# A change to a kernel

A Trainium2 kernel in raw Bass. Each change is traced through the code before it is run; then its result is given, and at the end why.

## The inputs

From the reference program:

~~~python
D_MODEL = 1024
BATCH = 1
SEQ = 512
DEPTH = 2
CTX_LEN = 256
GRID_W = 64
HEAD_DIM = 64
A_HEADS = 8
A_KV_HEADS = 2
A_WINDOW = 128
A_BLOCK = 128
B_HEADS = 8
NA_ROWS = 8
NA_COLS = 16
C_CH = 512
C_KSIZE = 31
M_HEADS = 4
M_DIM = 128
M_CHUNK = 128
N_BRANCH = 4
BRANCH_W = 512
N_EXPERTS = 16
EXPERT_FF = 1024
CAPACITY_FACTOR = 2
ROPE_BASE = 10000.0
LN_EPS = 1e-6
NEG_INF = -1e30
PROJ_SIZES = (A_HEADS * HEAD_DIM, A_KV_HEADS * HEAD_DIM, A_KV_HEADS * HEAD_DIM,
              B_HEADS * HEAD_DIM, B_HEADS * HEAD_DIM, B_HEADS * HEAD_DIM,
              2 * C_CH,
              M_HEADS * M_DIM, M_HEADS * M_DIM, M_HEADS * M_DIM, M_HEADS * M_DIM, 4 * M_HEADS)
PROJ_W = sum(PROJ_SIZES)
kernel_name = 'hybrid_dit_parallel_mixers_ec_moe'
_drawn_inputs = setup_inputs
def setup_inputs(seed: int = 0) -> dict:
    key = jax.random.key(seed)
    ks = jax.random.split(key, 40)
    f32 = jnp.float32
    D = D_MODEL
    beta = (8.0 * DEPTH) ** -0.25
    nrm = lambda k, shape, s: jax.random.normal(k, shape, f32) * s
    f_bias = jnp.linspace(3.0, 6.0, M_HEADS, dtype=f32)[None, :]
    mlstm_gate_b = jnp.concatenate([nrm(ks[10], (DEPTH, M_HEADS), 0.1), f_bias + nrm(ks[11], (DEPTH, M_HEADS), 0.1),
                                    nrm(ks[12], (DEPTH, M_HEADS), 0.1), f_bias + nrm(ks[13], (DEPTH, M_HEADS), 0.1)], axis=-1)
    return {
        'x': nrm(ks[0], (BATCH, SEQ, D), 1.0),
        'c': nrm(ks[1], (BATCH, D), 1.0),
        'ctx': nrm(ks[2], (BATCH, CTX_LEN, D), 1.0),
        'c_ctx': nrm(ks[3], (D,), 1.0),
        'w_mod': nrm(ks[4], (DEPTH, D, 6 * D), 0.5 * D ** -0.5),
        'b_mod': nrm(ks[5], (DEPTH, 6 * D), 0.02),
        'w_in': nrm(ks[6], (DEPTH, D, PROJ_W), D ** -0.5),
        'attn_sink': nrm(ks[7], (DEPTH, A_HEADS), 0.5),
        'na_rpb': nrm(ks[8], (DEPTH, B_HEADS, 2 * NA_ROWS - 1, 2 * NA_COLS - 1), 0.1),
        'conv_w': nrm(ks[9], (DEPTH, C_KSIZE, C_CH), C_KSIZE ** -0.5),
        'conv_b': nrm(ks[14], (DEPTH, C_CH), 0.02),
        'conv_ln_g': 1.0 + nrm(ks[15], (DEPTH, C_CH), 0.02),
        'conv_ln_b': nrm(ks[16], (DEPTH, C_CH), 0.02),
        'mlstm_gate_b': mlstm_gate_b,
        'w_branch': nrm(ks[17], (DEPTH, N_BRANCH, BRANCH_W, D), beta * BRANCH_W ** -0.5),
        'w_gate': nrm(ks[18], (DEPTH, D, N_BRANCH * D), D ** -0.5),
        'b_gate': nrm(ks[19], (DEPTH, N_BRANCH * D), 0.02),
        'w_out': nrm(ks[20], (DEPTH, D, D), beta * D ** -0.5),
        'ln1_g': 1.0 + nrm(ks[21], (DEPTH, D), 0.02),
        'ln1_b': nrm(ks[22], (DEPTH, D), 0.02),
        'w_router': nrm(ks[23], (DEPTH, D, N_EXPERTS), D ** -0.5),
        'w_exp_gate': nrm(ks[24], (DEPTH, N_EXPERTS, D, EXPERT_FF), D ** -0.5),
        'w_exp_up': nrm(ks[25], (DEPTH, N_EXPERTS, D, EXPERT_FF), D ** -0.5),
        'w_exp_down': nrm(ks[26], (DEPTH, N_EXPERTS, EXPERT_FF, D), beta * EXPERT_FF ** -0.5),
        'ln2_g': 1.0 + nrm(ks[27], (DEPTH, D), 0.02),
        'ln2_b': nrm(ks[28], (DEPTH, D), 0.02),
    }
def setup_inputs(seed=0):
    import zlib
    import numpy as np
    out = dict(_drawn_inputs(seed))
    spreads = {}
    factors = {'attn_sink': 64.0,
     'na_rpb': 64.0,
     'conv_b': 8.0,
     'conv_ln_g': 24.61,
     'conv_ln_b': 24.16,
     'b_gate': 8.0}
    for name, (base, spread) in spreads.items():
        noise = np.random.default_rng([zlib.crc32(name.encode()), seed]).standard_normal(out[name].shape)
        drawn = base * np.exp(spread * noise) if base else spread * noise
        out[name] = __import__('jax').numpy.asarray(drawn.astype(out[name].dtype))
    for name, factor in factors.items():
        out[name] = (out[name] * factor).astype(out[name].dtype)
    return out
~~~

## The kernel

This version passes the check below. Parts that the changes do not touch are left out, as marked.

~~~python
import concourse.bass as bass
from concourse import mybir
from contextlib import ExitStack, contextmanager
import numpy as np
P = 128
D = 1024
KD = D // P
DEPTH = 2
LAT, CTX = 512, 256
TOK = LAT + CTX
TL, TC = LAT // P, CTX // P
NT = TL + TC
# ... lines 13 to 15 left out
MH = 4
MU = 2 * MH
KS = 31
HALO = KS // 2
BW = 512
FB = BW // P
NBR = 4
E = 16
CAPL, CAPC = 2 * LAT // E, 2 * CTX // E
CAP = CAPL + CAPC
# ... lines 26 to 32 left out
NPROB, NSOFT, NTURN = 3, 5, 3
WB = 2048
QC = WB // KD
# ... lines 36 to 38 left out
AREA = 23072
MV = P + 1
MOD_BLOCKS = 6 * D // QC
MOD_FIRST = 8
IN_BLOCKS = 22
EXP_BLOCKS = 12
# ... lines 45 to 53 stand in the diff
S_CONV, S_AB, S_D, S_O, S_MERGE = 0, 4, 14, 20, 22
ROPE_AT = (12, 15, 17, 19, 25, 28)
# ... lines 56 to 61 left out
    before = sum(g < b for g in G_SPLITS)
# ... lines 63 to 69 left out
def ring_plan(l):
    def pair(g, i):
        return [("mod", layer, 2 * p + b) for layer, p in MOD_GROUPS[g][i:i + 1] for b in range(2)] if l == 0 else []
# ... lines 73 to 85 stand in the diff
    for g in (4, 5):
# ... lines 87 to 93 stand in the diff
ORD = [{key: FIRST[l] + i for i, key in enumerate(PLAN[l])} for l in range(DEPTH)]
def split_block(l, q):
# ... lines 96 to 102 stand in the diff
e_yH e_yL e_comb var std conv_sig conv_cent conv_var conv_std conv_normed m_abs m_log m_exps m_gate
p_var p_std z_gate r_cent r_exp e_sil q_var q_std conv_part ab_part d_part ab_out d_out
merge_part out_part ya_out ya_in yc_out yc_in conv_tapped x1_out x1_in pt_in0 pt_in1
""".split()
# ... lines 107 to 114 left out
    return sum(outs for _, _, _, outs in half_steps(l)[:i])
# ... lines 116 to 131 left out
        self.eng, self.sem, self.n, self.at = eng, sem, 0, None
# ... lines 133 to 140 left out
        self.sem, self.before, self.now = sem, 0, 0
    def by(self, k):
        self.now += k * Signal.turns
        return self.sem, k
    def at(self, v):
        return self.sem, v + self.before
    def next_layer(self):
        self.before, self.now = self.before + self.now, 0
# ... lines 149 to 162 left out
    def by(self, b, j):
        return (self.ring_used, 1) if self.place[b, j] is None else self.early.by(1)
# ... lines 165 to 167 left out
def build(nc, A, out):
# ... lines 169 to 173 left out
    with ctx:
# ... lines 175 to 180 left out
        def S(name, l=None):
            assert (name in LAYER_SIGNALS) == (l is not None), name
            return sems[name]
        mod_d = nc.dram_tensor("mod_d", (DEPTH, 2, 6 * D), f32, kind="Internal").ap()
# ... lines 185 to 191 left out
        hx = ctx.enter_context(nc.sbuf_tensor("hx", [P, 2 * KD * TOK], f32r))
# ... lines 193 to 196 left out
        modc = sb("modc", [P, 4, KD, 2])
# ... lines 198 to 201 left out
        ps = ctx.enter_context(nc.psum_tensor("ps", [P, 8, 512], f32))
        psf = ps[:, :, :].rearrange("p b n -> p (b n)")
        ident, ones, upper, lower = (consts[:, i * P:(i + 1) * P] for i in range(4))
# ... lines 205 to 207 left out
        def cut(t, at, *shape):
            n = int(np.prod(shape))
            assert at + n <= t.shape[1], (at, n, t.shape)
            v = t[:, at:at + n]
            if len(shape) == 2:
                v = v.rearrange("p (a b) -> p a b", a=shape[0])
            if len(shape) == 3:
                v = v.rearrange("p (a b c) -> p a b c", a=shape[0], b=shape[1])
            return v, at + n
# ... lines 217 to 219 left out
        ys, work = area[:, 0:NBR * FB * TOK], area[:, NBR * FB * TOK:AREA]
        WORK = AREA - NBR * FB * TOK
        h_hi, h_lo, _ = parts_of(hx, 0, KD, TOK)
        xn_hi, xn_lo, _ = parts_of(hx, 0, NT, D)
# ... lines 224 to 233 stand in the diff
                if runs and runs[-1][0] == layer:
                    runs[-1][3] += 1
                else:
                    runs.append([layer, p, i, 1])
            return runs
        xall, o = cut(ys, 0, NT, D)
        xhat, _ = cut(ys, o, NT, D)
        htmp, _ = cut(work, 0, 2, KD, P)
# ... lines 242 to 245 left out
        vB, _ = cut(ys, 2 * FB * TOK, NT, BW)
# ... lines 247 to 260 left out
        hD, _ = cut(ys, 0, NT, BW)
# ... lines 262 to 267 left out
        lf_c, _ = cut(mcols, o2, NT, MU)
# ... lines 269 to 278 left out
        m_row, _ = cut(work, oD, 3, P)
        sig_o, _ = cut(work, oG, 2, QC)
        zT, _ = cut(work, WORK - KD * TOK, KD, TOK)
# ... lines 282 to 288 left out
        h2t, _ = cut(work, 0, 2, KD, P)
        wr, _ = cut(work, 2 * D, KD, E)
# ... lines 291 to 300 left out
        xgT, _ = cut(ys, 0, KD, E, CAP)
        acc, o = cut(work, 0, NT, D)
        pair, o = cut(work, o, 2, TOK)
# ... lines 304 to 316 left out
        rows2, _ = cut(ys, NT * D, 4, D)
# ... lines 318 to 348 left out
        class Split:
# ... lines 350 to 354 left out
            def mixers_to(self, l, end):
                key = "split" + self.which
                for q in range(state.get((key, l), 0), min(end, MIX_SPLITS)):
                    n = split_block(l, q)
                    if self.which == "hi":
                        self.eng.wait_ge(ring_in[n % RING], 16 * (n // RING + 1))
                        if q >= 2:
                            self.eng.wait_ge(ring_used, split_block(l, q - 2) + 1)
                        nc.scalar.activation(part[:, q % 2, 0, :], raw[:, n % RING, :], ACT.Copy).then_inc(S("split_h"), 1)
                    else:
                        self.eng.wait_ge(S("split_h"), l * (MIX_SPLITS + EXP_BLOCKS * E) + q + 1)
                        self.tt.tensor_tensor(part[:, q % 2, 1, :], raw[:, n % RING, :],
                                              part[:, q % 2, 0, :].bitcast(f32), ALU.subtract).then_inc(S("split_p"), 1)
                    state[key, l] = q + 1
# ... lines 369 to 372 left out
            def leave(self):
                self.eng.drain().then_inc(stage, 1)
                self.k += 1
                self.eng.wait_ge(stage, 4 * self.k)
        state = {}
        def layer(l):
            @block.sync
            def _(sp):
                n = FIRST[l]
                p0, v0, g0 = l * MIX_SPLITS, l * NV * E, l * NG * E
# ... lines 383 to 392 left out
                def load(src, k, cols):
                    nonlocal n
                    slot_free(n)
                    dst = raw[:, n % RING, :]
                    if k:
                        dst = dst.rearrange("p (k n) -> p k n", k=k)
                        src = src[:, cols:cols + WB // k].rearrange("(k p) n -> p k n", p=P)
                    sp.dma_start(dst, src).then_inc(ring_in[n % RING], 16)
                    n += 1
# ... lines 402 to 417 left out
                with sp.Fori(0, E // 2) as i:
                    for j in range(2 * EXP_BLOCKS):
# ... lines 420 to 423 left out
                        else:
                            sp.wait_ge(S("split_v"), i * 2 * NV + (v0 + RING + before + 1))
# ... lines 426 to 431 left out
            def _(pool):
                st = state.setdefault("pool", Stages(pool))
                load = nc.gpsimd.dma_start
                split = Split(pool, "lo")
# ... lines 436 to 439 left out
                for dst, name in ((consts[:, :], "consts"), (s2T[:, :, :], "cT"), (iotas[:, :], "iotas"))[:3 if l == 0 else 0]:
                    load(dst, A[name]).then_inc(S("const_in"), 16)
                full = tiles_out(l)
                def load_mod_bias(g):
                    if g:
                        pool.wait_ge(*S("mod_moved", 0).at(g))
                    for layer, p, i, n in mod_runs(g):
                        src = A["b_mod"][layer:layer + 1, 4 * P * p:4 * P * (p + n)].rearrange("o (q c n) -> c o q n", q=n, c=4)
                        for c in range(4):
                            load(mod_tiles(g)[32 * c:32 * c + 2, 1, i * P:(i + n) * P].rearrange("s (q n) -> s q n", q=n),
                                 src[c].to_broadcast([2, n, P])).then_inc(*S("modb_in", 0).by(16))
                def store_mod(g):
                    pool.wait_ge(*S("mod_moved", 0).at(g + 1))
                    for layer, p, i, n in mod_runs(g):
                        dst = mod_d[layer, :, 4 * P * p:4 * P * (p + n)].rearrange("s (q c n) -> c s q n", q=n, c=4)
                        for c in range(4):
                            load(dst[c], mod_tiles(g)[32 * c:32 * c + 2, 0, i * P:(i + n) * P].rearrange("s (q n) -> s q n", q=n)
# ... lines 457 to 505 stand in the diff
                def load_bias(i):
                    _, hh, n = head_pairs(l)[withbias[i]]
                    o = (LAT // GRID_W - 1 - 2 * n) * GRID_W
# ... lines 509 to 514 stand in the diff
                st.leave()
# ... lines 516 to 529 stand in the diff
                        pool.wait_ge(*S("m_wrow", l).at(io + 1))
                        nc.gpsimd.tensor_tensor(m_qw[:, io % 2, :, :], m_qw[:, io % 2, :, :], y_v[3][:, :, ch * P:(ch + 1) * P],
# ... lines 532 to 541 stand in the diff
                st.leave()
                for v, src in enumerate((mod_d[l, 0:1, 2 * D:3 * D], mod_d[l, 1:2, 2 * D:3 * D],
                                         A["ln1_g"][l:l + 1, :], A["ln1_b"][l:l + 1, :])):
                    load(rows1[:, v, :], src.to_broadcast([P, D])).then_inc(*S("rows1_in", l).by(16))
                load(wr, A["w_router"][l].rearrange("(k p) e -> p k e", p=P)).then_inc(*S("router_in", l).by(16))
                for t in range(full + 1):
                    if t < full:
                        if t >= 2:
                            pool.wait_ge(*S("x1_out", l).at(16 * (t - 1)))
                        load(xt[:, t % 2, :], x_tile(l, t)).then_inc(*S(f"pt_in{t % 2}", l).by(16))
                    if t:
                        pool.wait_ge(*S("xn", l).at(t))
                        load(x1_d[t - 1], xt[:, (t - 1) % 2, :]).then_inc(*S("x1_out", l).by(16))
                pool.wait_ge(*S("x1_out", l).at(16 * full))
                st.leave()
                nc.gpsimd.memset(acc, 0.0).then_inc(*S("acc_zero", l).by(1))
                if l == 0:
                    load_mod_bias(4)
                pool.wait_ge(*S("slots", l).at(1))
                for v, row in enumerate((slotR, affR)):
                    load(slot_d[l, v, :, 0:full * P], row[0:E, 0:full * P]).then_inc(*S("slots_out", l).by(16))
                pool.wait_ge(*S("slots_out", l).at(32))
                st.leave()
                if l == 0:
# ... lines 566 to 572 stand in the diff
                with turns(pool, E // 2) as i:
                    for j in range(2):
# ... lines 575 to 577 left out
                        nc.gpsimd.tensor_copy(xg_hi, src).then_inc(*S("xg", l).by(1))
                        pool.drain()
                        nc.gpsimd.tensor_tensor(xg_lo, src, xg_hi.bitcast(f32), ALU.subtract
                                                ).then_inc(*S("xg", l).by(1))
                        pool.wait_ge(*S("e_put", l).at(i * 2 + j + 1))
                        for v in range(2):
                            load(pair[0:CAPL, v, 0:LAT], slot_d[l, v, bass.ds(e, 1), 0:LAT].to_broadcast([CAPL, LAT])
                                 ).then_inc(*S("pair_in", l).by(16))
                            if full == NT:
                                load(pair[CAPL:CAP, v, LAT:TOK],
                                     slot_d[l, v, bass.ds(e, 1), LAT:TOK].to_broadcast([CAPC, CTX])
                                     ).then_inc(*S("pair_in", l).by(16))
# ... lines 590 to 594 left out
                pool.wait_ge(*S("xg", l).at(2 * E))
                for v, src in enumerate((mod_d[l, 0:1, 5 * D:6 * D], mod_d[l, 1:2, 5 * D:6 * D],
                                         A["ln2_g"][l:l + 1, :], A["ln2_b"][l:l + 1, :])):
                    load(rows2[:, v, :], src.to_broadcast([P, D])).then_inc(*S("rows2_in", l).by(16))
                for t in range(full):
                    load(x2v[:, t, :], x1_d[t]).then_inc(*S("x1_in", l).by(16))
                st.leave()
                for t in range(full):
                    pool.wait_ge(*S("x2", l).at(t + 1))
                    dst = x_d[t] if l < DEPTH - 1 else out[0, t * P:(t + 1) * P, :]
                    load(dst, x2v[:, t, :]).then_inc(*S("x_out", l).by(16))
# ... lines 606 to 609 left out
            def _(pe):
# ... lines 611 to 617 left out
                p0, v0, g0 = l * MIX_SPLITS, l * NV * E, l * NG * E
# ... lines 619 to 644 left out
                def mod_pair(g, i):
                    if g and i == 0:
                        pe.wait_ge(*S("mod_moved", 0).at(min(g, 4)))
                    ws = [take(), take()]
                    for k in range(KD):
                        for c in range(4):
                            last = mm(ps[32 * c:32 * c + 2, MOD_BANKS[g], i * P:(i + 1) * P], s2T[:, k, :],
# ... lines 652 to 657 stand in the diff
                        passes(psf[0:2, c * QC:(c + 1) * QC], [(s2T[:, k, :], w[:, k, :]) for k in range(KD)]).then_inc(ring_used, 1)
                    pe.wait_ge(*S("mod_row", l).at(MOD_FIRST // 2))
                    for v in range(2):
                        for k in range(KD):
                            o = (v * KD + k) * 2
# ... lines 663 to 668 stand in the diff
                        pe.wait_ge(*S("h_tmp", l).at(t - 1))
                    for k in range(KD):
                        last = nc.tensor.transpose(psf[:, t % 2 * D + k * P:t % 2 * D + (k + 1) * P],
                                                   xhat[:, t, k * P:(k + 1) * P], ident)
                    last.then_inc(*S("xhat_T", l).by(1))
# ... lines 674 to 705 left out
                def rope(j):
# ... lines 707 to 711 left out
                    src = y_v[0][:, j, 0:LAT] if j < FB else kA[:, j - FB, 0:LAT]
                    mm(ps[:, 6, :], rot, src, start=True, stop=True).then_inc(*S("rope_rot", l).by(1))
# ... lines 714 to 720 stand in the diff
                    u, b0, nb = gs[w]
# ... lines 722 to 773 left out
                def conv_square(j):
                    if j == 0:
                        pe.wait_ge(*S("conv_cent", l).at(FB))
                    pe.wait_ge(*S("conv_sq", l).at(j + 1))
                    for a, b, bk in cuts:
                        last = mm(ps[:, 6 + bk, 0:b - a], ones, csq[:, j % 2, a:b], start=j == 0, stop=j == FB - 1)
# ... lines 780 to 786 stand in the diff
                mm(ps[:, 1, 0:NT * MU], ones, lf_c[:, :, :], start=True, stop=True).then_inc(*S("m_cum", l).by(1))
                pe.wait_ge(*S("m_u", l).at(1))
                nr = NT * MU
                nc.tensor.transpose(ps[0:nr, 2, 0:P], u_c[:, :, :].rearrange("p t m -> p (t m)"), ident).then_inc(*S("m_uT", l).by(1))
# ... lines 791 to 846 left out
                def turn_o(g):
# ... lines 848 to 851 left out
                    for b in range(2):
                        last = nc.tensor.transpose(ps[:, 2 + g % 2, b * P:(b + 1) * P],
# ... lines 854 to 861 stand in the diff
                        if g >= 2:
                            pe.wait_ge(*S("o_gated", l).at(g - 1))
                        last = token_major(ps[:, g % 2, 0:QC], w, 0, QC, t)
# ... lines 865 to 873 stand in the diff
                for it in range(2 * NBR):
# ... lines 875 to 897 left out
                for t in range(full + 2):
# ... lines 899 to 913 left out
                    if t >= 2:
                        pe.wait_ge(*S("h2_tmp", l).at(t - 1))
                        if t == 2:
                            pe.wait_ge(*S("router_in", l).at(16))
# ... lines 918 to 920 left out
                if l == 0:
                    mod_pair(4, 0)
                    mod_pair(4, 1)
                pe.wait_ge(*S("r_aff", l).at(1))
                for t in range(full):
                    last = nc.tensor.transpose(psf[0:E, 2 * 512 + t * P:2 * 512 + (t + 1) * P], aff[:, t, :], ident)
                last.then_inc(*S("r_affT", l).by(1))
# ... lines 928 to 934 stand in the diff
                    last = nc.tensor.transpose(ps[:, 4, t * E:(t + 1) * E], slotR[0:E, t * P:(t + 1) * P], ident[0:E, 0:E])
# ... lines 936 to 964 left out
                with turns(pe, E // 2) as i:
                    for j in range(2):
                        pe.wait_ge(*S("xg", l).at(i * 4 + 2 * j + 2))
# ... lines 968 to 1002 left out
            def _(act):
# ... lines 1004 to 1006 left out
                split = Split(act, "hi")
# ... lines 1008 to 1026 left out
                for u in range(NT):
                    if l == 0:
                        split.mixers_to(l, max(u - 3, 0))
                    act.wait_ge(*S("xhat_T", l).at(u + 1))
                    if u >= 2:
                        act.wait_ge(*S("h_done", l).at(u - 1))
                    modulate(htmp[:, u % 2, :, :], u, u % 2 * D, 0, S("h_tmp", l))
                    act.wait_ge(*S("h_tmp", l).at(u + 1))
                    fn(h_hi[:, :, u * P:(u + 1) * P], htmp[:, u % 2, :, :], ACT.Copy).then_inc(*S("h_hi", l).by(1))
                st.leave()
                pa = conv_parts(l)
                for j in range(FB):
# ... lines 1039 to 1046 left out
                    split.mixers_to(l, S_CONV + j + 3)
                def copies(name, groups, done, depth, between={}):
                    pa = group_parts(name, l, groups)
# ... lines 1050 to 1057 stand in the diff
                            fn(vA[:, idx, :], ps[:, bank, 0:P], ACT.Copy)
                            last = fn(gates[:, idx, :], ps[:, bank, P:P + 4 * MH], ACT.Copy)
                        elif what == "vB":
                            t, half = idx
# ... lines 1062 to 1066 left out
                        else:
                            dst = {"qA": y_v[0], "kA": kA, "qB": y_v[1], "kB": kB, "qD": y_v[3], "kD": kD}[what]
                            scale = QSCALE if what in ("qA", "qB") else MSCALE if what == "kD" else 1.0
                            if what[0] == "q" and not ctx_out:
                                last = fn(dst[:, idx, 0:LAT], ps[:, bank, :], ACT.Copy, scale=scale)
                            else:
# ... lines 1073 to 1079 stand in the diff
                g = 0
                for s in range(len(us) + TLAG):
# ... lines 1082 to 1089 left out
                    if s < len(us):
# ... lines 1091 to 1093 left out
                        act.wait_ge(*S("a_max", l).at(s + 1))
                        for h2 in range(2):
                            nm = sf[:, 4 + h2:5 + h2]
                            if kind == "A":
                                fn(sf[:, 8 + h2:9 + h2], sink_b[:, 2 * hh + h2:2 * hh + h2 + 1], ACT.Exp, bias=nm)
# ... lines 1099 to 1104 stand in the diff
                own.wait()
# ... lines 1106 to 1122 left out
                for j in range(FB):
                    conv_silu(j)
# ... lines 1125 to 1130 stand in the diff
                        io = outs_before(l, i)
                        act.wait_ge(*S("m_arg", l).at(io + 1))
                        for q in range(MH):
                            row, u = m_pt[:, io % 2, q, :], d * MH + q
# ... lines 1135 to 1151 left out
                for g in range(2 * full):
# ... lines 1153 to 1155 left out
                    else:
                        act.wait_ge(ring_used, ORD[l]["in", S_O + half] + 1)
# ... lines 1158 to 1166 stand in the diff
                    for j in range(FB):
                        act.wait_ge(*pa.of(*gate_part(l, it, j)))
# ... lines 1169 to 1252 left out
            def _(dve):
# ... lines 1254 to 1267 left out
                def standardise(src, dst, sf, var, std, count):
# ... lines 1269 to 1273 left out
                    V.tensor_scalar(sf[:, 14:15], sf[:, 13:14], EPS, None, ALU.add).then_inc(*var.by(1))
# ... lines 1275 to 1280 left out
                else:
                    dve.wait_ge(*S("x2", l).at(0))
                for t in range(NT):
                    own(standardise(xall[:, t, :], xhat[:, t, :], stat[:, t % 2, :], S("var", l), S("std", l), t + 1))
                def move_mod(g):
                    banks = mod_tiles(g)
                    dve.wait_ge(ring_used, max(ORD[0]["mod", layer, 2 * p + 1] for layer, p in MOD_GROUPS[g]) + 1)
                    dve.wait_ge(*S("modb_in", 0).at(64 * sum(len(mod_runs(k)) for k in range(g + 1))))
                    if g:
                        dve.wait_ge(*S("mod_stored", 0).at(64 * sum(len(mod_runs(k)) for k in range(g))))
                    w = len(MOD_GROUPS[g]) * P
                    for c in range(4):
# ... lines 1293 to 1298 stand in the diff
                        dve.wait_ge(ring_used, c + 2)
                        V.tensor_tensor(mod_row[0:2, c * QC:(c + 2) * QC], psf[0:2, c * QC:(c + 2) * QC],
                                        mod_bias[0:2, c * QC:(c + 2) * QC], ALU.add).then_inc(*S("mod_row", l).by(1))
                    dve.wait_ge(*S("mod_cols", l).at(1))
# ... lines 1303 to 1316 stand in the diff
                chains = 2 * len(segs)
# ... lines 1318 to 1353 left out
                def rope(j):
# ... lines 1355 to 1361 left out
                    own(V.tensor_tensor(q, q, rope_s, ALU.add))
                share = -(-len(taps) // (S_D - S_AB - 3))
# ... lines 1364 to 1372 stand in the diff
                assert not taps
                own.wait()
                dve.drain().then_inc(*S("conv_tapped", l).by(1))
                split.mixers_to(l, S_D)
# ... lines 1377 to 1381 left out
                for s in range(len(us) + OLAG):
                    if s < len(us):
# ... lines 1384 to 1393 left out
                        for h2 in range(2):
                            row = prob[:, s % NPROB * 2 + h2, :]
                            floor = sink_b[:, 2 * hh + h2:2 * hh + h2 + 1] if kind == "A" else NEG
                            if nl:
                                o = P if t == 0 else 0
                                add = band[:, o:o + nl] if kind == "A" else bias[:, 2 * (i % 2) + h2, :]
# ... lines 1400 to 1412 left out
                    if 1 <= s <= len(us):
# ... lines 1414 to 1424 left out
                        for h2 in range(2):
                            row = prob[:, u % NPROB * 2 + h2, 0:hi - lo + CTX]
# ... lines 1427 to 1450 left out
                dve.wait_ge(*S("conv_sum", l).at(1))
# ... lines 1452 to 1457 stand in the diff
                dve.wait_ge(*S("conv_std", l).at(1))
                own(V.reciprocal(cstd[:, 0:nt], cstd[:, 0:nt]))
                own.wait()
                dve.wait_ge(*S("conv_cent", l).at(FB))
# ... lines 1462 to 1469 stand in the diff
                dirs = [slice(d * MH, (d + 1) * MH) for d in range(2)]
                F = [ps[:, 0, d * NT * MH:(d + 1) * NT * MH].rearrange("p (t m) -> p t m", t=NT) for d in range(2)]
                for d, c in enumerate(dirs):
# ... lines 1473 to 1490 left out
                V.tensor_scalar(top[:, 0:nr], ident[0:nr, 0:nr], upto[:, P - 1:P], None, ALU.mult).then_inc(*S("m_cm", l).by(1))
# ... lines 1492 to 1527 left out
                def carry(i):
                    j, d, ch, _ = hs[i]
# ... lines 1530 to 1581 left out
                for g in range(2 * full):
# ... lines 1583 to 1586 left out
                    dve.wait_ge(*S("o_turned", l).at(g + 1))
# ... lines 1588 to 1594 stand in the diff
                for it in range(2 * NBR):
                    if l == 0 and it == NBR:
                        dve.wait_ge(*S("mod_stored", 0).at(64 * sum(len(mod_runs(k)) for k in range(4))))
                    for j in range(FB):
# ... lines 1599 to 1614 left out
                dve.wait_ge(*S("rows1_in", l).at(64))
# ... lines 1616 to 1676 left out
                V.tensor_scalar(slotR[0:E, 0:nt], took[0:E, 0:nt], -1.0, None, ALU.add).then_inc(*S("slots", l).by(1))
# ... lines 1678 to 1706 left out
                def add(c, base):
# ... lines 1708 to 1796 left out
    for i, (name, half) in enumerate([("qA", 0), ("qA", 1), (None, 0), (None, 0), ("qB", 0), ("qB", 1), ("kB", 0), ("kB", 1),
                                      ("vB", 0), ("vB", 1), ("ca", 0), ("cg", 0), ("ca", 1), ("cg", 1), ("qD", 0), ("qD", 1),
                                      ("kD", 0), ("kD", 1), ("vD", 0), ("vD", 1), ("oD", 0), ("oD", 1)]):
# ... lines 1800 to 1827 left out
    half, nf = HD // 2, HD // 4
# ... lines 1829 to 1850 left out
~~~

## The check

Each version is built for the chip and then run in the instruction-level simulator with its race detector on. The run must end, and the outputs must be finite and agree with the reference within bounds. A version can fail by a data race, a semaphore race, a deadlock, NaN or inf, wrong values, a read of memory that it has not written, or a refusal by the build. The simulator fills memory that was never written with NaN and refuses most reads of bytes that still belong to an earlier tile.

## Change 1, to the kernel above

~~~diff
--- before.py
+++ after.py
@@ -45,9 +45,9 @@
 MIX_SPLITS = IN_BLOCKS + 2 * 2 * NBR
 G_SPLITS = (5,)
 AHEAD = 2
-MOD_GROUPS = (((0, 4), (0, 5)), ((0, 6), (0, 7), (0, 8), (0, 9)), ((0, 10), (0, 11), (1, 0), (1, 1)),
-              ((1, 2), (1, 3)), ((1, 4), (1, 5), (1, 6), (1, 7)), ((1, 8), (1, 9), (1, 10), (1, 11)))
-MOD_BANKS = (4, 7, 4, 4, 7, 5)
+MOD_GROUPS = (((0, 4), (0, 5)), ((0, 6), (0, 7), (0, 8), (0, 9)), ((0, 10), (0, 11), (1, 0)),
+              ((1, 1), (1, 2), (1, 3), (1, 4)), ((1, 5), (1, 6), (1, 7), (1, 8)), ((1, 9), (1, 10), (1, 11)))
+MOD_BANKS = (4, 7, 7, 4, 7, 5)
 NG, NV = len(G_SPLITS), EXP_BLOCKS - len(G_SPLITS)
 BRANCHES = (1, 2, 3, 0)
 IN_ORDER = (10, 11, 12, 13, *range(10), *range(14, 22))
@@ -73,13 +73,10 @@
     plan = [("mod", 0, b) for b in range(MOD_FIRST)] + pair(0, 0) + pair(0, 1) if l == 0 else []
     for q in range(IN_BLOCKS):
         if q in MOD_AB:
-            plan += pair(1, MOD_AB.index(q))
+            plan += pair(*MOD_AB[q])
         if q in MOD_D:
-            plan += pair(2, MOD_D.index(q))
-        if q in MOD_O:
-            plan += pair(3, MOD_O.index(q))
+            plan += pair(*MOD_D[q])
         plan.append(("in", q))
-    plan += pair(3, 1)
     for it in range(2 * NBR):
         plan += [("gate", it, 0), ("gate", it, 1), ("branch", it)]
     plan += [("out", c) for c in range(4)]
@@ -87,7 +84,8 @@
         for i in range(len(MOD_GROUPS[g])):
             plan += pair(g, i)
     return plan
-MOD_AB, MOD_D, MOD_O = (5, 6, 7, 8), (15, 16, 17, 18), (21,)
+MOD_AB = {5: (1, 0), 6: (1, 1), 7: (1, 2), 8: (1, 3), 9: (2, 0), 10: (2, 1), 11: (2, 2)}
+MOD_D = {15: (3, 0), 16: (3, 1), 17: (3, 2), 18: (3, 3)}
 PLAN = [ring_plan(l) for l in range(DEPTH)]
 FIRST = [sum(len(p) for p in PLAN[:l]) + l * EXP_BLOCKS * E for l in range(DEPTH)]
 B_EXP = [FIRST[l] + len(PLAN[l]) for l in range(DEPTH)]
@@ -96,7 +94,7 @@
     return ORD[l]["in", q] if q < IN_BLOCKS else ORD[l]["gate", (q - IN_BLOCKS) // 2, (q - IN_BLOCKS) % 2]
 LAYER_SIGNALS = """
 mod_bias params_in mod_row mod_out x_in conv_zero rope_in bias_in0 bias_in1 a_moved a_scaled
-a_max rows1_in router_in slots slots_out rows2_in acc_zero put_zero e_put e_val pair_in xg x2 x_out mod_cols modb_in mod_moved mod_stored modc_in modc_one h_tmp h_hi h_done xhat_T
+a_max rows1_in router_in slots slots_out rows2_in acc_zero put_zero e_put e_val pair_in xg x2 x_out mod_cols modb_in mod_moved mod_stored modt_in mod_turned h_tmp h_hi h_done xhat_T
 conv_glu rope_done rope_rot conv_sum conv_sq conv_sumsq a_exp a_scores a_probT a_turned a_out a_values m_cum
 m_u m_uT m_cm m_cmT m_nM m_args m_rows m_scores m_arg m_keys m_weights m_wrow m_qh m_num m_mm m_kw m_state m_outer o_sig o_mm o_gated o_out
 o_turned z_part p_y xn xn_hi xn_lo h2_tmp xn_T r_logits r_aff r_affT r_slotT g_out g_mm e_acc e_hid e_turned e_hH e_hL
@@ -224,10 +222,11 @@
         y_v = [cut(ys, i * FB * TOK, FB, TOK)[0] for i in range(NBR)]
         mod_row, o = cut(work, 0, MOD_FIRST * QC)
         mod_bias, _ = cut(work, o, MOD_FIRST * QC)
-        mod_ab, _ = cut(ys, 2 * FB * TOK, 2, 4 * P)
-        mod_w, _ = cut(work, 9500, 2, 4 * P)
+        mod_ab, _ = cut(ys, 3 * FB * TOK - 8 * P, 2, 4 * P)
+        mod_w, o = cut(work, WORK - 8 * P, 2, 4 * P)
+        modt, _ = cut(work, WORK - 8 * P, P)
         def mod_tiles(g):
-            return mod_ab if g == 1 else mod_w
+            return mod_ab if g in (1, 2) else mod_w
         def mod_runs(g):
             runs = []
             for i, (layer, p) in enumerate(MOD_GROUPS[g]):
@@ -457,49 +456,50 @@
                                  ).then_inc(*S("mod_stored", 0).by(16))
                 def stored(g):
                     pool.wait_ge(*S("mod_stored", 0).at(64 * sum(len(mod_runs(k)) for k in range(g + 1))))
-                def load_modc(layer, vs):
-                    for v in vs:
+                def load_modt(layer, v0, v1):
+                    for v in range(v0, v1):
                         row = (0, 1, 3, 4)[v]
                         for s in range(2):
-                            load(modc[:, v, :, s], mod_d[layer, s, row * D:(row + 1) * D].rearrange("(k p) -> p k", p=P),
-                                 allow_slow_non_contiguous=True).then_inc(*S("modc_in", l).by(16))
-                    pool.wait_ge(*S("modc_in", l).at(32 * len(vs)))
-                    for v in vs:
-                        if v % 2:
-                            nc.gpsimd.tensor_scalar(modc[:, v, :, :], modc[:, v, :, :], 1.0, None, ALU.add
-                                                    ).then_inc(*S("modc_one", l).by(1))
+                            at = (2 * (v - v0) + s) * KD
+                            load(modt[at:at + KD, :], mod_d[layer, s, row * D:(row + 1) * D].rearrange("(k n) -> k n", n=P)
+                                 ).then_inc(*S("modt_in", l).by(16))
                 if l == 0:
                     for t in range(NT):
                         load(xall[:, t, :], x_tile(l, t)).then_inc(*S("x_in", l).by(16))
                 if l == 0:
                     load(mod_bias[0:2, :], A["b_mod"][0:1, 0:MOD_FIRST * QC].to_broadcast([2, MOD_FIRST * QC])
                          ).then_inc(*S("mod_bias", l).by(16))
+                if l:
+                    pool.wait_ge(*S("mod_stored", l).at(0))
+                    load_modt(l, 0, 4)
                 load(conv_c[:, :, :], A["conv_c"][l]).then_inc(*S("params_in", l).by(16))
                 load(gate_b[:, :], A["mlstm_gate_b"][l:l + 1, :].to_broadcast([P, 4 * MH])).then_inc(*S("params_in", l).by(16))
                 load(sink_b[:, :], A["attn_sink"][l:l + 1, :].to_broadcast([P, HEADS])).then_inc(*S("params_in", l).by(16))
                 load(mgate_b[:, :, :], A["b_gate"][l]).then_inc(*S("params_in", l).by(16))
                 pool.wait_ge(*S("params_in", l).at(64))
-                if l:
-                    load_modc(l, (0, 1, 2, 3))
-                st.leave()
+                st.leave()
+                if l == 0:
+                    load_mod_bias(0)
                 nc.gpsimd.memset(cpad, 0.0).then_inc(*S("conv_zero", l).by(1))
+                if l == 0:
+                    store_mod(0)
+                split.mixers_to(l, 1)
+                st.leave()
                 split.mixers_to(l, 2)
                 if l == 0:
-                    load_mod_bias(0)
-                    store_mod(0)
+                    stored(0)
                     load_mod_bias(1)
-                    stored(0)
-                st.leave()
                 load(rope_t, A["rope"][:, 0:2 * LAT].rearrange("p (a n) -> p a n", a=2)).then_inc(*S("rope_in", l).by(16))
                 load(rot, A["rope"][:, 2 * LAT:2 * LAT + P]).then_inc(*S("rope_in", l).by(16))
                 pool.wait_ge(*S("rope_in", l).at(32))
                 if l == 0:
                     store_mod(1)
-                    stored(1)
+                    load_mod_bias(2)
+                    store_mod(2)
                 pool.wait_ge(*S("conv_tapped", l).at(1))
                 load(yc_d[:, :, 0:full * P], yc[:, :, 0:full * P]).then_inc(*S("yc_out", l).by(16))
                 split.mixers_from(l, S_D)
-                split.mixers_to(l, S_D + 2)
+                split.mixers_to(l, S_D + 1)
                 pool.wait_ge(*S("yc_out", l).at(16))
                 st.leave()
                 withbias = biased(l)
@@ -509,6 +509,8 @@
                     load(bias[:, 2 * (i % 2):2 * (i % 2) + 2, :], A["bias"][l, :, 2 * hh:2 * hh + 2, o:o + LAT]
                          ).then_inc(*S(f"bias_in{i % 2}", l).by(16))
                 for i in range(len(withbias)):
+                    if i == 2:
+                        split.mixers_to(l, S_D + 2)
                     if i >= 2:
                         pool.wait_ge(*S("a_moved", l).at(withbias[i - 2] + 1))
                     load_bias(i)
@@ -516,14 +518,16 @@
                 load(y_v[2][:, :, 0:full * P], yc_d[:, :, 0:full * P]).then_inc(*S("yc_in", l).by(16))
                 load(ya_d, ys[:, 0:FB * TOK]).then_inc(*S("ya_out", l).by(16))
                 if l == 0:
-                    load_mod_bias(2)
+                    load_mod_bias(3)
+                split.mixers_to(l, S_O)
+                if l == 0:
+                    store_mod(3)
+                split.mixers_to(l, S_O + 1)
+                if l == 0:
+                    stored(3)
+                pool.wait_ge(*S("ya_out", l).at(16))
+                st.leave()
                 split.mixers_to(l, S_O + 2)
-                if l == 0:
-                    load_modc(0, (2, 3))
-                    store_mod(2)
-                    stored(2)
-                pool.wait_ge(*S("ya_out", l).at(16))
-                st.leave()
                 for i, (j, d, ch, outs) in enumerate(half_steps(l)):
                     if outs:
                         io = outs_before(l, i)
@@ -532,10 +536,8 @@
                                                 ALU.mult).then_inc(*S("m_qh", l).by(1))
                 st.leave()
                 if l == 0:
-                    load_mod_bias(3)
-                split.mixers_to(l, S_MERGE + 2)
-                if l == 0:
-                    store_mod(3)
+                    load_modt(0, 2, 4)
+                split.mixers_to(l, S_MERGE + 1)
                 st.leave()
                 load(ys[:, 0:FB * TOK], ya_d).then_inc(*S("ya_in", l).by(16))
                 split.mixers_to(l, MIX_SPLITS)
@@ -566,7 +568,6 @@
                     store_mod(4)
                     load_mod_bias(5)
                     store_mod(5)
-                    stored(5)
                 st.leave()
                 r0 = B_EXP[l]
                 h0 = l * (MIX_SPLITS + EXP_BLOCKS * E) + MIX_SPLITS
@@ -652,6 +653,10 @@
                                       ws[c // 2][:, k, c % 2 * P:(c % 2 + 1) * P], start=k == 0, stop=k == KD - 1)
                             if k == KD - 1 and c % 2:
                                 last.then_inc(ring_used, 1)
+                def turn_modt(rows):
+                    pe.wait_ge(*S("modt_in", l).at(2 * rows))
+                    nc.tensor.transpose(ps[:, 4, 0:rows], modt[0:rows, :], ident[0:rows, 0:rows]
+                                        ).then_inc(*S("mod_turned", l).by(1))
                 if l == 0:
                     for c in range(MOD_FIRST):
                         w = take()
@@ -663,6 +668,8 @@
                             last = nc.tensor.transpose(ps[:, 4, o:o + 2], mod_row[0:2, v * D + k * P:v * D + (k + 1) * P],
                                                        ident[0:2, 0:2])
                     last.then_inc(*S("mod_cols", l).by(1))
+                else:
+                    turn_modt(8 * KD)
                 st.leave()
                 for t in range(NT):
                     if t >= 2:
@@ -714,7 +721,7 @@
                 project("ab_part", AB_GROUPS, S("ab_out", l), 3,
                         {0: lambda: pe.wait_ge(*S("conv_glu", l).at(3)), 2: lambda: pe.wait_ge(*S("conv_glu", l).at(4)),
                          **{ROPE_AT[j]: lambda j=j: rope(j) for j in range(6)}},
-                        {} if l else {b: lambda i=i: mod_pair(1, i) for i, b in enumerate(MOD_AB)})
+                        {} if l else {b: lambda at=at: mod_pair(*at) for b, at in MOD_AB.items()})
                 st.leave()
                 us, gs = head_pairs(l), turn_groups(l)
                 def values(w):
@@ -780,7 +787,7 @@
                     last.then_inc(*S("conv_sumsq", l).by(1))
                 project("d_part", D_GROUPS, S("d_out", l), 2,
                         {4: conv_sum, **{6 + 2 * j: lambda j=j: conv_square(j) for j in range(FB)}},
-                        {} if l else {b: lambda i=i: mod_pair(2, i) for i, b in enumerate(MOD_D)})
+                        {} if l else {b: lambda at=at: mod_pair(*at) for b, at in MOD_D.items()})
                 st.leave()
                 for d, tri in enumerate((upper, lower)):
                     mm(ps[:, 0, d * NT * MH:(d + 1) * NT * MH], tri, lf_c[:, :, d * MH:(d + 1) * MH], start=True, stop=True)
@@ -854,8 +861,6 @@
                                                    hD[:, t, half * QC + b * P:half * QC + (b + 1) * P], ident)
                     last.then_inc(*S("o_turned", l).by(1))
                 for half in range(2):
-                    if l == 0 and half:
-                        mod_pair(3, 0)
                     w = take_split()
                     for t in range(full):
                         g = half * full + t
@@ -865,9 +870,9 @@
                         last.then_inc(*(S("o_mm", l).by(1) if t < full - 1 else (ring_used, 1)))
                         if g:
                             turn_o(g - 1)
-                if l == 0:
-                    mod_pair(3, 1)
                 turn_o(2 * full - 1)
+                if l == 0:
+                    turn_modt(4 * KD)
                 st.leave()
                 pa = merge_parts(l)
                 g = 0
@@ -928,7 +933,7 @@
                 if l == 0:
                     mod_pair(4, 2)
                     mod_pair(4, 3)
-                    for i in range(4):
+                    for i in range(3):
                         mod_pair(5, i)
                 pe.wait_ge(*S("slots", l).at(1))
                 for t in range(full):
@@ -1050,8 +1055,8 @@
                     for g, (b, j, count, _, what, idx) in enumerate(groups):
                         if g in between:
                             between[g]()
-                        if l == 0 and what == "vB" and idx == (0, 0):
-                            act.wait_ge(*S("mod_stored", 0).at(128))
+                        if l == 0 and what == "vB" and idx == (TL, 0):
+                            act.wait_ge(*S("mod_stored", 0).at(64 * sum(len(mod_runs(k)) for k in range(3))))
                         act.wait_ge(*pa.of(ORD[l]["in", b], j))
                         bank = 2 * (g % depth)
                         if what == "vA":
@@ -1073,7 +1078,7 @@
                                 last = fn(even(dst[:, idx, :]), ps[:, bank:bank + 2, 0:TOK // 2], ACT.Copy, scale=scale)
                         last.then_inc(*done.by(1))
                         if j == count - 1:
-                            split.mixers_to(l, b + 3)
+                            split.mixers_to(l, min(b + 3, S_D + 1 if b < S_D else S_O + 1))
                 copies("ab_part", AB_GROUPS, S("ab_out", l), 3)
                 st.leave()
                 us, gs = head_pairs(l), turn_groups(l)
@@ -1099,6 +1104,8 @@
                             row = prob[:, s % NPROB * 2 + h2, 0:hi - lo + CTX]
                             last = fn(row, row, ACT.Exp, bias=nm, accum_out=sf[:, 6 + h2:7 + h2])
                         last.then_inc(*S("a_exp", l).by(1))
+                        if s == 4:
+                            split.mixers_to(l, S_D + 2)
                 st.leave()
                 act.wait_ge(*S("m_abs", l).at(1))
                 own(fn(lt_c[:, :, :], lt_c[:, :, :], ACT.Exp, scale=-1.0))
@@ -1125,6 +1132,7 @@
                 st.leave()
                 act.wait_ge(*S("m_args", l).at(1))
                 fn(ex_c[:, :, :, :], ex_c[:, :, :, :], ACT.Exp).then_inc(*S("m_exps", l).by(1))
+                split.mixers_to(l, S_O + 2)
                 act.wait_ge(*S("m_exps", l).at(1))
                 for i, (j, d, ch, outs) in enumerate(half_steps(l)):
                     if outs:
@@ -1158,9 +1166,10 @@
                     if g >= 2:
                         act.wait_ge(*S("o_gated", l).at(g - 1))
                     fn(sig_o[:, g % 2, :], ps[:, g % 2, 0:QC], ACT.Sigmoid).then_inc(*S("o_sig", l).by(1))
-                    if t == full - 1 and (l or half):
-                        split.mixers_to(l, S_O + half + 3)
-                st.leave()
+                    if t == full - 1 and not half:
+                        split.mixers_to(l, S_O + 3)
+                st.leave()
+                split.mixers_to(l, S_MERGE + 2)
                 pa = merge_parts(l)
                 g = 0
                 for it in range(2 * NBR):
@@ -1293,6 +1302,12 @@
                         r = slice(32 * c, 32 * c + 2)
                         last = V.tensor_tensor(banks[r, 0, 0:w], ps[r, MOD_BANKS[g], 0:w], banks[r, 1, 0:w], ALU.add)
                     last.then_inc(*S("mod_moved", 0).by(1))
+                def take_modt(v0, v1):
+                    dve.wait_ge(*S("mod_turned", l).at(1))
+                    for v in range(v0, v1):
+                        V.tensor_scalar(modc[:, v, :, :].rearrange("p k s -> p s k"),
+                                        ps[:, 4, (v - v0) * 2 * KD:(v - v0 + 1) * 2 * KD].rearrange("p (s k) -> p s k", s=2),
+                                        float(v % 2), None, ALU.add)
                 if l == 0:
                     dve.wait_ge(*S("mod_bias", l).at(16))
                     for c in range(0, MOD_FIRST, 2):
@@ -1303,14 +1318,16 @@
                     for v in range(2):
                         src = ps[:, 4, v * 2 * KD:(v + 1) * 2 * KD].rearrange("p (k s) -> p k s", k=KD)
                         V.tensor_scalar(modc[:, v, :, :], src, float(v % 2), None, ALU.add)
+                else:
+                    take_modt(0, 4)
                 st.leave()
                 for u in range(NT):
+                    if l == 0 and u == 1:
+                        move_mod(0)
                     dve.wait_ge(*S("h_hi", l).at(u + 1))
                     c = slice(u * P, (u + 1) * P)
                     V.tensor_tensor(h_lo[:, :, c], htmp[:, u % 2, :, :], h_hi[:, :, c].bitcast(f32), ALU.subtract
                                     ).then_inc(*S("h_done", l).by(1))
-                if l == 0:
-                    move_mod(0)
                 st.leave()
                 split = Split(dve, "lo", V)
                 segs = [(0, 0, LAT), (LSEG, LAT, CTX)] if ctx_out else [(0, 0, LAT)]
@@ -1364,9 +1381,9 @@
                 for q in range(S_AB + 2, S_D - 1):
                     convolve(share)
                     split.mixers_to(l, q + 1)
+                    if l == 0 and q in (9, 12):
+                        move_mod({9: 1, 12: 2}[q])
                     if q == S_AB + 6:
-                        if l == 0:
-                            move_mod(1)
                         dve.wait_ge(*S("rope_in", l).at(32))
                     if q >= S_AB + 6:
                         rope(q - S_AB - 6)
@@ -1452,6 +1469,8 @@
                 for j in range(FB):
                     p_, y = result(6, y_v[2][:, j, :])
                     V.scalar_tensor_tensor(y, p_, -1.0 / BW, y, ALU.mult, ALU.add).then_inc(*S("conv_cent", l).by(1))
+                if l == 0:
+                    move_mod(3)
                 dve.wait_ge(*S("conv_sumsq", l).at(FB))
                 p_, y = result(6, cstd)
                 V.tensor_scalar(y, p_, 1.0 / BW, EPS, ALU.mult, ALU.add).then_inc(*S("conv_var", l).by(1))
@@ -1462,8 +1481,6 @@
                 for j in range(FB):
                     V.tensor_tensor(y_v[2][:, j, 0:nt], y_v[2][:, j, 0:nt], cstd[:, 0:nt], ALU.mult
                                     ).then_inc(*S("conv_normed", l).by(1))
-                if l == 0:
-                    move_mod(2)
                 st.leave()
                 own(V.memset(m_c[:, 0, :], 0.0))
                 dve.wait_ge(*S("m_cum", l).at(1))
@@ -1588,7 +1605,7 @@
                     V.tensor_copy(y_v[3][:, 2 * half:2 * half + 2, t * P:(t + 1) * P],
                                   ps[:, 2 + g % 2, 0:QC].rearrange("p (b n) -> p b n", b=2)).then_inc(*S("o_out", l).by(1))
                 if l == 0:
-                    move_mod(3)
+                    take_modt(2, 4)
                 st.leave()
                 pa = merge_parts(l)
                 g = 0
~~~

### Trace

1. Hunks in order.
- Groups regrouped: sizes 2, 4, 3, 4, 4, 3; banks 4, 7, 7, 4, 7, 5.
- `ring_plan` and the MOD maps: group 1 before blocks 5-8, group 2 before 9-11, group 3 before 15-18; the O-stage pairs go.
- Signals: `modc_in modc_one` become `modt_in mod_turned`.
- Tiles: `mod_ab` and `mod_w` move, `modt` is added on the start of `mod_w`, group 2 uses `mod_ab`.
- Pool: `load_modt` replaces the scattered `load_modc`; loads, stores and splits are reordered; `stored(5)` goes.
- PE: `turn_modt` into bank 4; new hooks in AB and D; O-stage pairs go; group 5 has three pairs.
- Act: the vB wait moves to `(TL, 0)`; splits are capped and added later.
- DVE: `take_modt`; moves 0, 1, 2, 3 change place.

2. Do the group sizes agree everywhere? Groups 0-5 list (0,4) to (1,11), 20 pairs, each once. Runs are 1, 1, 2, 1, 1, 1, group 2 splitting at (1,0). A run gives four DMAs of 16, so 64. The waits use `64 * sum(len(mod_runs(k)) ...)`: 64, 128, 256, 320, 384, 448. PE's `range(3)` matches group 5, and the plan uses `len(MOD_GROUPS[g])`. All agree.

3. Does PE consume blocks in plan order? The plan puts `pair(*MOD_AB[q])` before `("in", q)`; PE's hooks are keyed by the same q. Both O-stage pairs are gone from plan and PE. The order holds.

4. Tile addresses. `3 * FB * TOK - 8 * P` = 9216 - 1024 = 8192, so `mod_ab` is ys 8192..9216. `vB` starts at 6144 with 512 a tile: tiles 4 and 5 are those bytes. Act writes tiles 0-3 without touching them and at `idx == (TL, 0)` waits for 256, all stores of groups 0-2. Half 0 precedes half 1, so every later write is covered. In the preceding stage these bytes are xhat tile 2; `load_mod_bias(1)` now follows `st.leave()`, after PE's transposes. Closed.

5. Do groups 1 and 2 share `mod_ab` and bank 7 safely? `load_mod_bias(2)` waits mod_moved 2, after row 1 was read. `move_mod(2)` waits mod_stored 128 before overwriting row 0. `mod_pair(2, 0)` waits mod_moved 2 before rewriting bank 7. AB groups at depth 3 use banks 0-5, and rope bank 6. Ordered.

6. Can that wait lock PE and DVE? DVE's loop runs q = 6..12. At q = 9 it splits block 9, then moves group 1. PE stands at `mod_pair(2, 0)`, having used block 8; block 9 is only two ring places behind that pair's first block. Act splits block 9 after copying block 7 (b + 3 = 10). Group 1 ended before block 8, so `move_mod(1)` goes and PE resumes. Rope 0 at group 12 belongs to block 8, assuming the usual 128-column groups. At q = 12 block 12 is needed and the last group 2 pair lies before block 11; PE's rope 3, which could wait on DVE, comes after that pair. Act blocked at vB tile 4 needs only pool's `store_mod(2)`, fed by this move. No cycle.

7. Move 0 at `u == 1`. DVE needs pair (0, 1) from PE and modb_in 64 from pool, which issues that load first after `leave`. The PE site of `mod_pair(0, ...)` is left out; it is not before the t loop. Inside the loop at t up to 4 it is reachable: t = 4 needs h_tmp 3, act u = 2, which needs h_done 1, DVE u = 0. After the loop it would lock, since t = 5 needs h_tmp 4, act u = 3, which needs h_done 2, behind this move. The deciding line is unseen; this remains an open risk.

8. Split handover. Pool now does block 1 after `leave`, DVE continues from 2, both incrementing split_p. In the printed `mixers_to`, DVE's q = 2 waits split_h only, and act's hi 2 waits for block 0 used. Could DVE increment before pool does block 1? `mixers_from` is left out, as is DVE's call to it. The existing handover at S_D has the same shape: DVE does block 13 after conv_tapped and pool block 14. Whether `mixers_from` waits on split_p is unseen; open.

9. Attention splits. Act splits block 15 at s = 4; pool does its half before `load_bias(2)`. Act s = 4 needs a_max 5 from DVE. If the third biased pair were at index 4 or less, pool and DVE would wait on each other. `head_pairs` order is left out. An A-first order, plain or alternating, puts it at 5 or later; open, but narrow. The old version split block 15 during AB, so the ring already held block 15 beyond two mod blocks.

10. Group 3 in D. Depth 2 uses banks 0-3, convolution 6 and 7, so bank 4 is free. Move 3 follows conv_cent and needs the pair before block 18. PE's `conv_square(0)` needs conv_cent, already given; pool's splits to S_O stand before `store_mod(3)`, and act reaches block 17 after copying 15. `load_mod_bias(3)` waits mod_moved 3, met in AB. PE reaches the pair. No cycle.

11. `modt`. Layer 0: four DMAs, 64 = 2 * 32 rows. Layer 1: eight, 128 = 2 * 64. Rows `(2 * (v - v0) + s) * KD` end at 32 or 64. The transpose is [rows, 128] to [128, rows] in bank 4; in the O stage banks 0-3 hold the other work. `take_modt` reads columns as (s k) and writes modc viewed as p s k, adding 1 for v = 1, 3. DVE reads a single PSUM input; legal. The next `st.leave()` orders readers of modc. `zT` covers 4640..10784, including modt, but is merge-stage data and PE and DVE leave first.

12. DRAM order. `load_modt(0, 2, 4)` reads rows 3 and 4, p = 6..9, group 1, after `stored(3)`. rows1 reads p = 4, 5 and rows2 p = 10, 11, both stored by then. Layer 1 waits `mod_stored.at(0)`, the complete layer 0 total, before reading. The Trainium skill says a DMA reading what another wrote needs its completion semaphore; this wait gives it.

13. `mod_w` now at work 9760..10784. acc and pair end at 7680; the later work cuts are left out. Apart from `zT` (step 11) and `modt`, the printed lines show no overlap.

14. Late splits. Block 21 hi follows m_exps, needing block 19 used; pool's half precedes its m_qh work. Block 22 follows half 0 of O, block 23 the next `leave`. Each waits only on finished blocks.

15. Weighing. No printed line yields a certain fault. The riskiest printed access is `mod_ab` under vB tiles 4 and 5, closed by act's wait for all stores of groups 0-2. The main open places are move 0 against the unseen PE pair, then the split handover. The forecast is a pass, with deadlock the most likely alternative.

Verdict before the run: it passes the check (chance of passing: 66 in 100).

### Result

The version passed the check.

## Why change 1 passed

A near version deadlocked:

~~~text
DeadlockException: Deadlock detected!
simulate(): machine quiescent with 11 timeline(s) still parked — deadlock:
  The program has branches, so an instruction said to be still to come may never run.
  Core 0: PL is stuck at I-13645 (DMACopy, kernel.py:464): mod_stored (Sem128) is 448 and must be >= 896. Everything found on this core that adds to it has run; PL I-644 (DMACopy, kernel.py:455) is the last in program order.
[cut]
~~~

From that version to this one:

~~~diff
--- before.py
+++ after.py
@@ -471,5 +471,5 @@
                          ).then_inc(*S("mod_bias", l).by(16))
                 if l:
-                    stored(5)
+                    pool.wait_ge(*S("mod_stored", l).at(0))
                     load_modt(l, 0, 4)
                 load(conv_c[:, :, :], A["conv_c"][l]).then_inc(*S("params_in", l).by(16))
~~~

The near version broke at Pool's wait at the head of layer 1, before `load_modt(l, 0, 4)` reads `mod_d`. The change drops `stored(5)` in layer 0, so for group 5's stores this is the only explicit wait on `mod_stored`; the earlier groups are also covered by `stored(3)` and by `move_mod(5)`.

The rule comes from the code. `at(v)` returns `v + self.before`, and `next_layer` folds the previous layer's increments into `before`. The groups have 1, 1, 2, 1, 1, 1 runs, seven in all; four DMAs of 16 each make 7 * 64 = 448. In layer 1 `before` is therefore 448, and `S("mod_stored", l).at(0)` means 448: every layer 0 store has landed and nothing more is demanded.

The near version called `stored(5)` there. That helper computes `.at(64 * ...)` = `.at(448)`, which in layer 1 is 448 + 448 = 896. The literal 0 in `S("mod_stored", 0)` does not select layer 0's base. The message agrees: `mod_stored` "is 448 and must be >= 896", and everything that adds to it has run. Layer 1 stores no modulation, so Pool's DMACopy I-13645 could never start.

That a dependent DMA must wait for the first one's completion semaphore is a DMA skill page rule; the wait at 448 meets it. Omitting the wait was not run.

On a chip. No chip run of this version is shown, and a pass in the simulator leaves that open.

The trace in hindsight. Step 12 decided it: it read `mod_stored.at(0)` in layer 1 as "the complete layer 0 total", which is the 448 that step 2 had counted. It did not spell out `before`, nor ask what a call of `stored(5)` would demand there (896); step 15 ranked `mod_ab` as riskier instead. 

Steps 7, 8, 9 and 13 rested on left-out lines: the site of `mod_pair(0, ...)`, `mixers_from`, the order of `head_pairs`, and later `work` cuts. Step 6 assumed group widths and guessed at rope 3. The pass settles, for the simulator, that moves 0, 1 and 2 and the splits of step 9 do not lock, and that the handover of step 8 and the tile of step 13 raised no fault in this run.

To carry over. When a change makes a later layer wait for an earlier layer's DMAs on a running semaphore count, evaluate the wait helper with the base in force where it is called: the target must cover the DMAs waited for and be a count that the semaphore can reach, here 448 and not 896.
